# A change to a kernel

A Trainium2 kernel in raw Bass. Each change is traced through the code before it is run; then its result is given, and at the end why.

## The inputs

From the reference program:

~~~python
D_MODEL = 1024
BATCH = 1
SEQ = 1024
DEPTH = 2
CHUNK = 64
N_META = 16
HEAD_DIM = 64
N_GROUPS = 4
GROUP_W = D_MODEL // N_GROUPS
MIX_W = N_GROUPS * GROUP_W
CONV_K = 3
SWA_HEADS = GROUP_W // HEAD_DIM
SWA_KV_HEADS = SWA_HEADS // 2
SWA_GQA = SWA_HEADS // SWA_KV_HEADS
SWA_WINDOW = 128
SWA_WIN_CHUNKS = SWA_WINDOW // CHUNK
ROPE_THETA = 500000.0
ROPE_DIMS = HEAD_DIM // 4
RET_HEADS = GROUP_W // HEAD_DIM
RET_THETA = 10000.0
RET_EPS = 1e-6
RWKV_HEADS = GROUP_W // HEAD_DIM
DECAY_LORA = 32
A_LORA = 32
V_LORA = 32
G_LORA = 64
RWKV_GN_EPS = 64e-5
D_FF = 256 * round(8 * D_MODEL / 3 / 256)
LN_EPS = 1e-5
ALPHA = (2 * DEPTH) ** 0.25
BETA = (8 * DEPTH) ** -0.25
CONV_P = 3 * GROUP_W
SWA_P = SWA_HEADS * HEAD_DIM + 2 * SWA_KV_HEADS * HEAD_DIM
RET_P = 4 * GROUP_W
RWKV_SIZES = (GROUP_W, GROUP_W, GROUP_W, DECAY_LORA, A_LORA, G_LORA)
RWKV_P = sum(RWKV_SIZES)
IN_SIZES = (CONV_P, SWA_P, RET_P, RWKV_P)
IN_P = sum(IN_SIZES)
~~~

The reference program's inputs, by name, type and shape:

~~~text
x: float32 [1, 1024, 1024]
meta_tokens: float32 [16, 1024]
ln_in_g: float32 [1024]
ln_in_b: float32 [1024]
w_in: float32 [2, 1024, 3200]
conv_w: float32 [2, 3, 256]
swa_sinks: float32 [2, 4]
rwkv_mu: float32 [2, 896]
rwkv_w0: float32 [2, 256]
rwkv_w_up: float32 [2, 32, 256]
rwkv_a0: float32 [2, 256]
rwkv_a_up: float32 [2, 32, 256]
rwkv_g_up: float32 [2, 64, 256]
rwkv_k_k: float32 [2, 256]
rwkv_k_a: float32 [2, 256]
rwkv_r_k: float32 [2, 4, 64]
rwkv_gn_w: float32 [2, 256]
rwkv_gn_b: float32 [2, 256]
rwkv_v0: float32 [1, 256]
rwkv_v_down: float32 [1, 256, 32]
rwkv_v_up: float32 [1, 32, 256]
w_out: float32 [2, 1024, 1024]
ln1_g: float32 [2, 1024]
ln1_b: float32 [2, 1024]
ffn_w_up: float32 [2, 1024, 5632]
ffn_conv_w: float32 [2, 3, 5632]
ffn_w_down: float32 [2, 2816, 1024]
ln2_g: float32 [2, 1024]
ln2_b: float32 [2, 1024]
~~~

## The kernel

This version passes the check below. Parts that the changes do not touch are left out, as marked.

~~~python
from contextlib import ExitStack
import concourse.bass as bass
import numpy as np
from concourse import mybir
F32 = mybir.dt.float32
ALU = mybir.AluOpType
ACT = mybir.ActivationFunctionType
AX = mybir.AxisListType
DEPTH, D, META, SEQ = 2, 1024, 16, 1024
TOK = META + SEQ
P = 128
KD = D // P
D_FF = 2816
KF = D_FF // P
HD = 64
ALPHA = (2 * DEPTH) ** 0.25
LN_EPS, RET_EPS, GN_EPS = 1e-5, 1e-6, 64e-5
DECAY_SCALE = float(np.exp(-0.5))
TILES = [(0, META)] + [(META + P * j, P) for j in range(SEQ // P)]
NT = len(TILES)
GROUPS = 3
PER_GROUP = NT // GROUPS
CHUNKS = [(0, 348), (348, 348), (696, 344)]
NCH = len(CHUNKS)
SLOTS = 3
NEG = -1e30
IN_TILES = ["r0", "r1", "k0", "k1", "v0", "v1", "lo", "cc0", "cx0", "cb0", "cc1", "cx1", "cb1",
            "rq0", "rq1", "rk0", "rk1", "rv0", "rv1", "rg0", "rg1", "sq0", "sq1", "sk", "sv"]
FEATURES = IN_TILES[:13] + ["lw0", "lw1", "la0", "la1", "lg0", "lg1", "lt", "lv0", "lv1",
                            "ss0", "bo0", "ss1", "bo1"] \
    + IN_TILES[13:21] + ["pq0", "pq1", "pk0", "pk1"] + IN_TILES[21:25] + ["tq0", "tq1", "tk"]
FI = {name: i for i, name in enumerate(FEATURES)}
NF = len(FEATURES)
NUP = 2 * KF
N_IN = len(IN_TILES)
UNIQUE = N_IN + KD + NUP + KF
USES = list(range(N_IN)) + [N_IN + k for _ in range(GROUPS) for k in range(KD)] \
    + [N_IN + KD + m for m in range(NUP)] + [N_IN + KD + NUP + k for _ in range(GROUPS) for k in range(KF)]
NUSE = len(USES)
assert NUSE % SLOTS == 0 and NT % GROUPS == 0
USE_OUT, USE_UP, USE_DOWN = N_IN, N_IN + GROUPS * KD, N_IN + GROUPS * KD + NUP
VECTOR_STEPS = 242
LEVELS = 5
LEVELS_OF = [3] + [LEVELS] * (NT - 1)
LEVEL_BASE = [sum(LEVELS_OF[j % 2:j:2]) for j in range(NT)]
NLEV_OF = [sum(LEVELS_OF[b::2]) for b in range(2)]
RWKV_LAG = 9
CHAIN = 2 * (NT - 1)
C_SIZES = dict(ident=128, ones=128, permS=128, permR=128, maskML=256, lvl=LEVELS * 128, m2=128, m2T=128,
               i64=64, reset=TOK, alphaI=128, dmask=512, qdec=256, kdec=256, kdecM=256, glen=4, swmask=192,
               eps=3, one=1)
C_AT = {}
for _n, _s in C_SIZES.items():
    C_AT[_n] = sum(C_SIZES[m] for m in C_AT)
NC_COLS = sum(C_SIZES.values())
P_SIZES = dict(mu=7, w0=2, a0=2, v0=2, k_k=2, k_a=2, r_k=2, gn_w=2, gn_b=2, conv=6, ffn=3 * NUP, sink=4,
               up=256, vdown=64, vup=256)
P_AT = {}
for _n, _s in P_SIZES.items():
    P_AT[_n] = sum(P_SIZES[m] for m in P_AT)
NP_COLS = sum(P_SIZES.values())
ROWS, RW = 18, TOK + 2
MIXER_END = KD * TOK
STAGE = 6400
def staggered(tile_program, count, lag):
    live = []
    started = rounds = 0
    while live or started < count:
        if started < count and rounds == started * lag:
            live.append(tile_program(started))
            started += 1
        live = [prog for prog in live if next(prog, "ended") != "ended"]
        rounds += 1
def build(nc, x, meta, weights, params, lnp, consts, tables, out, stop=99):
    with ExitStack() as ctx:
        def sb(name, cols):
            return ctx.enter_context(nc.sbuf_tensor(name, [P, cols], F32))
        def sem(name):
            return ctx.enter_context(nc.semaphore(name))
# ... lines 80 to 86 left out
        mixT = pool_[:, 0:MIXER_END].rearrange("p (k t) -> p k t", k=KD)
        rows = pool_[:, MIXER_END:MIXER_END + ROWS * RW].rearrange("p (k t) -> p k t", k=ROWS)
# ... lines 89 to 93 left out
        def flat_rows(r, n):
            return pool_[:, MIXER_END + r * RW:MIXER_END + r * RW + n]
        def c(name, n=None):
            a = C_AT[name]
            return con[:, a:a + (n or C_SIZES[name])]
        def pc(name, i=0):
            a = P_AT[name] + i
            return par[:, a:a + 1]
        def row(r, a=0, n=TOK):
            return rows[:, r, 2 + a:2 + a + n]
        ident = c("ident")
        psum = ctx.enter_context(nc.psum_tensor("psum", [P, 8, 512], F32))
        def bank(b):
            return psum[:, b, :]
        at = [0]
        def small_cols(n):
            at[0] += n
            return small[:, at[0] - n:at[0]]
# ... lines 112 to 118 left out
        mx, nm, rsum, es, den, rden = (small_cols(4) for _ in range(6))
        sk4 = small_cols(4)
        def st(a, n):
            return stage[:, a:a + n]
        def rwkv_set(buf):
            return dict(
                BK=buf[:, 0:512].rearrange("p (t m k) -> p t m k", t=2, m=2),
                Vt=buf[:, 512:768],
                X=buf[:, 768:1280].rearrange("p (h k) -> p h k", h=4),
                S1=buf[:, 1280:2304].rearrange("p (h m s) -> p h m s", h=4, m=2),
                S2=buf[:, 2304:3328].rearrange("p (h m s) -> p h m s", h=4, m=2),
                TT=buf[:, 3328:4352].rearrange("p (h m s) -> p h m s", h=4, m=2),
                Y1=buf[:, 4352:4864].rearrange("p (h s) -> p h s", h=4),
                AU=buf[:, 4864:5376].rearrange("p (h s) -> p h s", h=4),
                GT=buf[:, 5376:5632].rearrange("p (c t k) -> p c t k", c=2, t=2),
                Fs=buf[:, 5632:5888].rearrange("p (c t k) -> p c t k", c=2, t=2),
                ET=buf[:, 5888:6144].rearrange("p (t s) -> p t s", t=2))
        rw = [rwkv_set(st(0, 6144)), rwkv_set(pool_[:, 2 * TOK:2 * TOK + 6144])]
        Zb = st(6144, 256).rearrange("p (b t k) -> p b t k", b=2, t=2)
        rKt, rVt = st(0, 256), st(256, 256)
        rSM = st(512, 512).rearrange("p (h s) -> p h s", h=4)
        rS = st(1024, 128).rearrange("p (t k) -> p t k", t=2)
        Vs = st(0, NT * P).rearrange("p (j k) -> p j k", j=NT)
        SC = st(1152, 1024).rearrange("p (h s) -> p h s", h=4)
        PR = st(2176, 1024).rearrange("p (h s) -> p h s", h=4)
        PT = st(3200, 1024).rearrange("p (m h s) -> p m h s", m=2, h=4)
        Os = st(4224, 256)
# ... lines 146 to 149 left out
        N = dict(
# ... lines 151 to 161 left out
            a_rope=3, a_init=1, a_vt=NCH, a_vtc=NCH, a_sc=NT, a_scm=NT, a_max=NT, a_exp=NT, a_es=NT, a_rden=NT,
# ... lines 163 to 168 left out
        S = {name: sem(name) for name in N}
# ... lines 170 to 173 left out
        def apart(eng, value):
            eng.compute_val(value)
            eng.wait_ge(s_in, 48)
            return value
        def slot_read(i, eng, L):
            if i < USE_OUT:
                eng.wait_ge(S["feat_mm"], L * N["feat_mm"] + NCH * (FI[IN_TILES[i]] + 1))
            elif USE_UP <= i < USE_DOWN:
                eng.wait_ge(S["up_mm"], L * N["up_mm"] + NCH * (i - USE_UP + 1))
            else:
                ph, i0, K = (0, USE_OUT, KD) if i < USE_UP else (1, USE_DOWN, KF)
                gi, k = divmod(i - i0, K)
                if k == K - 1:
                    eng.wait_ge(S["tok_mm"], L * N["tok_mm"] + ph * NT + (gi + 1) * PER_GROUP)
                else:
                    eng.wait_ge(S["tok_k"], L * N["tok_k"] + ph * GROUPS * (KD - 1) + gi * (K - 1) + k + 1)
# ... lines 190 to 278 left out
        def _(a):
# ... lines 280 to 288 left out
            with a.Fori(0, DEPTH) as L:
                def evac(name, r, func=ACT.Copy, bias=None, parts=P, dst=None):
                    for ch, (t0, n) in enumerate(CHUNKS):
                        a.wait_ge(S["feat_mm"], L * N["feat_mm"] + FI[name] * NCH + ch + 1)
                        d = row(r, t0, n) if dst is None else dst[:, t0:t0 + n]
                        kw = {} if bias is None else dict(bias=bias[:parts])
                        act(d[:parts], psum[:parts, ch, :n], func, **kw).then_inc(S["feat_ready"], 1)
                def heads_out(j, n, *banks):
                    for hh, b in enumerate(banks):
                        ins = act(Ybuf[:n, j * 256:(j + 1) * 256].rearrange("p (t h k) -> p t h k", t=2, h=2)[:, :, hh],
                                  b[:n, 0:128].rearrange("p (t k) -> p t k", t=2), ACT.Copy)
                    return ins
# ... lines 301 to 397 left out
                for j, (t0, n) in enumerate(TILES):
                    a.wait_ge(S["r_tr"], L * N["r_tr"] + j + 1)
                    act(rVt[:n], bank(4)[:n, 0:256], ACT.Copy).then_inc(S["r_vc"], 1)
                    a.wait_ge(S["r_o"], L * N["r_o"] + j + 1)
                    heads_out(j, n, bank(7), bank(4)).then_inc(S["r_oc"], 1)
                a.wait_ge(S["r_oc"], L * N["r_oc"] + NT)
                act(flat_rows(0, NT * 256), Ybuf, ACT.Square).then_inc(S["r_sq"], 1)
                a.wait_ge(S["r_ssq"], L * N["r_ssq"] + 1)
                act(s2, s1, ACT.Sqrt, bias=eps_ret, scale=1.0 / HD).then_inc(S["r_sd"], 1)
                if stop <= 3:
                    return
# ... lines 409 to 415 left out
                for b in range(NCH):
                    js = range(4 * b, min(4 * b + 4, NT))
                    a.wait_ge(S["a_vt"], L * N["a_vt"] + b + 1)
                    for j in js:
                        n = TILES[j][1]
                        ins = act(Vs[:n, j, :], bank(3 + b)[:n, (j % 4) * P:(j % 4 + 1) * P], ACT.Copy)
                    ins.then_inc(S["a_vtc"], 1)
                for j, (t0, n) in enumerate(TILES):
                    a.wait_ge(S["a_max"], L * N["a_max"] + j + 1)
                    for h in range(4):
                        ins = act(PR[:n, h, :], SC[:n, h, :], ACT.Exp, bias=nm[:n, h:h + 1],
                                  accum_out=rsum[:n, h:h + 1])
                    ins.then_inc(S["a_exp"], 1)
                    act(es[:n], sk4[:n], ACT.Exp).then_inc(S["a_es"], 1)
                    a.wait_ge(S["a_pt"], L * N["a_pt"] + j + 1)
                    for m in range(2):
                        ins = act(PT[:, m, :, :n], bank(5 + m).rearrange("p (h s) -> p h s", h=4)[:, :, :n], ACT.Copy)
                    ins.then_inc(S["a_ptc"], 1)
                    a.wait_ge(S["a_oT"], L * N["a_oT"] + j + 1)
                    act(mixT[:, 2:4, t0:t0 + n],
                                      bank(7)[:, 256:512].rearrange("p (t s) -> p t s", t=2)[:, :, :n], ACT.Copy).then_inc(S["a_mix"], 1)
                if stop <= 4:
                    return
                def ln_part(ph, q):
                    t0, n = TILES[q]
                    i = ph * NT + q
                    a.wait_ge(S["ln_mv"], L * N["ln_mv"] + i + 1)
                    act(sd[:n], mv[:n, 1:2], ACT.Sqrt, bias=eps_ln[:n]).then_inc(S["ln_sd"], 1)
                    a.wait_ge(S["ln_T"], L * N["ln_T"] + i + 1)
                    for b in range(2):
                        ins = act(hT[:, 4 * b:4 * b + 4, t0:t0 + n],
                                  bank(6 + b).rearrange("p (k t) -> p k t", k=4)[:, :, :n], ACT.Copy)
                    ins.then_inc(S["ln_hT"], 1)
# ... lines 449 to 468 left out
        def _(pe):
# ... lines 470 to 480 left out
            with pe.Fori(0, DEPTH) as L:
# ... lines 482 to 484 left out
                def at(value, few=False):
                    return apart(pe, value) if narrow[0] or few else value
                def next_slot():
                    i = use[0]
                    use[0] += 1
                    pe.wait_ge(S[f"slot{i % SLOTS}_loaded"], L * N[f"slot{i % SLOTS}_loaded"] + 16 * (i // SLOTS + 1))
                    return slots[:, i % SLOTS, :]
                def chunk_free(f, ready):
                    if f >= NCH:
                        pe.wait_ge(S[ready], L * N[ready] + f - NCH + 1)
                def feature(name, pairs, parts=P):
                    for ch, (t0, n) in enumerate(CHUNKS):
                        chunk_free(FI[name] * NCH + ch, "feat_ready")
                        for k, (lhsT, rhs) in enumerate(pairs):
                            ins = mm(psum[:parts, ch, :n], lhsT, rhs[:, t0:t0 + n], start=k == 0,
                                     stop=k == len(pairs) - 1)
                        ins.then_inc(S["feat_mm"], 1)
                    return ins
                def projection_in(name):
                    w = next_slot()
                    for ch, (t0, n) in enumerate(CHUNKS):
                        chunk_free(FI[name] * NCH + ch, "feat_ready")
                        for k in range(KD):
                            ins = mm(psum[:, ch, :n], w[:, k * P:(k + 1) * P], hT[:, k, t0:t0 + n],
                                     start=k == 0, stop=k == KD - 1)
                        ins.then_inc(S["feat_mm"], 1)
# ... lines 511 to 532 left out
                def transpose(dst, src, n):
                    return pe.transpose(dst, src, ident[:n, :n])
# ... lines 535 to 551 left out
                    def scores(lhs_row, b, hh):
                        pb = 64 * hh
                        for ct in range(2):
                            dst = bank(b).rearrange("p (t m s) -> p t m s", t=2, m=2)[:n, ct, :, :n]
                            ins = mm(dst, rows[pb:pb + 64, lhs_row + ct, 2 + t0:2 + t0 + n],
                                     rows[pb:pb + 64, ct:ct + 8:7, 2 + t0:2 + t0 + n], start=True, stop=True)
                        return ins
# ... lines 559 to 626 left out
                    def y_out(h):
                        return bank(b0 + 2 + h % 2)[:, 256 * (h % 2) + h // 2 * HD:256 * (h % 2) + (h // 2 + 1) * HD]
# ... lines 629 to 675 left out
                for j, (t0, n) in enumerate(TILES):
                    narrow[0] = j == 0
                    if j:
                        pe.wait_ge(S["r_state"], at(L * N["r_state"] + j))
                        pe.wait_ge(S["r_oc"], at(L * N["r_oc"] + j))
                    for ct in range(2):
                        transpose(bank(3)[:n, ct * P:(ct + 1) * P], row(2 + ct, t0, n), P)
                        ins = transpose(bank(4)[:n, ct * P:(ct + 1) * P], row(4 + ct, t0, n), P)
                    ins.then_inc(S["r_tr"], 1)
                    if j:
                        pe.wait_ge(S["r_sm"], at(L * N["r_sm"] + j))
                    for h in range(4):
                        ct, pb = h // 2, 64 * (h % 2)
                        ins = mm(bank(5 + h % 2)[:n, ct * P:ct * P + n], rows[pb:pb + 64, 2 + ct, 2 + t0:2 + t0 + n],
                                 rows[pb:pb + 64, ct, 2 + t0:2 + t0 + n], start=True, stop=True)
                    ins.then_inc(S["r_sc"], 1)
                    pe.wait_ge(S["r_kc"], at(L * N["r_kc"] + j + 1))
                    pe.wait_ge(S["r_vc"], at(L * N["r_vc"] + j + 1))
                    pe.wait_ge(S["r_sm"], at(L * N["r_sm"] + j + 1))
                    for h in range(4):
                        ct, pb = h // 2, 64 * (h % 2)
                        o = bank(7 - 3 * (h % 2))[:n, ct * HD:(ct + 1) * HD]
                        ins = mm(o, rSM[:n, h, :n], rVt[:n, h * HD:(h + 1) * HD], start=True, stop=j == 0)
                        if j:
                            ins = mm(o,
                                     rows[pb:pb + 64, 12 + ct, 2 + t0:2 + t0 + n], rS[pb:pb + 64, ct, :],
                                     start=False, stop=True)
                    ins.then_inc(S["r_o"], 1)
                    for h in range(4):
                        ct, pb = h // 2, 64 * (h % 2)
                        ins = mm(bank(3)[pb:pb + 64, ct * HD:(ct + 1) * HD], rKt[:n, h * HD:(h + 1) * HD],
                                 rVt[:n, h * HD:(h + 1) * HD], start=True, stop=True)
                    ins.then_inc(S["r_kv"], 1)
                narrow[0] = True
# ... lines 710 to 724 left out
                for b in range(NCH):
                    for j in range(4 * b, min(4 * b + 4, NT)):
                        t0, n = TILES[j]
                        ins = transpose(bank(3 + b)[:n, (j % 4) * P:(j % 4 + 1) * P], row(3, t0, n), P)
                    ins.then_inc(S["a_vt"], 1)
                narrow[0] = True
                pe.wait_ge(S["a_rope"], at(L * N["a_rope"] + 3))
                pe.wait_ge(S["a_vtc"], at(L * N["a_vtc"] + NCH))
                for j, (t0, n) in enumerate(TILES):
                    narrow[0] = j == 0
                    if j:
                        pe.wait_ge(S["a_scm"], at(L * N["a_scm"] + j))
                    for h in range(4):
# ... lines 738 to 740 left out
                        dst = bank(3 + h // 2)[:n]
# ... lines 742 to 745 left out
                        if j > 1:
                            ins = mm(dst[:, o + 64:o + 256], q, rows[kv:kv + 64, 2, 2 + t0 - 64:2 + t0 + P],
                                     start=True, stop=True)
                    ins.then_inc(S["a_sc"], 1)
                    pe.wait_ge(S["a_exp"], at(L * N["a_exp"] + j + 1))
                    if j:
                        pe.wait_ge(S["a_ptc"], at(L * N["a_ptc"] + j))
                    for m in range(2):
                        for h in range(4):
                            ins = transpose(bank(5 + m)[:, h * P:h * P + n], PR[:n, h, m * P:(m + 1) * P], n)
                    ins.then_inc(S["a_pt"], 1)
                    pe.wait_ge(S["a_ptc"], at(L * N["a_ptc"] + j + 1))
                    if j:
                        pe.wait_ge(S["a_mix"], at(L * N["a_mix"] + j))
                    for h in range(4):
                        kv = 64 * (h // 2)
                        dst = bank(7)[:n, h * HD:(h + 1) * HD]
                        ins = mm(dst, PT[:META, 0, h, :n], Vs[:META, 0, kv:kv + 64], start=True, stop=j == 0)
                        if j > 1:
                            mm(dst, PT[64:128, 0, h, :n], Vs[64:128, j - 1, kv:kv + 64], start=False, stop=False)
                        if j:
                            ins = mm(dst, PT[:, 1, h, :n], Vs[:, j, kv:kv + 64], start=False, stop=True)
                    ins.then_inc(S["a_o"], 1)
                    pe.wait_ge(S["a_on"], at(L * N["a_on"] + j + 1))
                    for ct in range(2):
                        ins = transpose(bank(7)[:, 256 + ct * P:256 + ct * P + n], Os[:n, ct * P:(ct + 1) * P], n)
                    ins.then_inc(S["a_oT"], 1)
                if stop <= 4:
                    return
                def ln_transposes(ph, q):
                    t0, n = TILES[q]
                    narrow[0] = q == 0
                    i = ph * NT + q
                    pe.wait_ge(S["ln_b"], at(L * N["ln_b"] + i + 1))
                    if i:
                        pe.wait_ge(S["ln_hT"], at(L * N["ln_hT"] + i))
                    for k in range(KD):
                        ins = transpose(psum[:, 6 + k // 4, (k % 4) * P:(k % 4) * P + n],
                                        lnx[:n, q % 2, k * P:(k + 1) * P], n)
                    ins.then_inc(S["ln_T"], 1)
                    narrow[0] = False
# ... lines 787 to 830 left out
        def _(v):
# ... lines 832 to 850 left out
            with v.Fori(0, DEPTH) as L:
                v.wait_ge(S["layer_open"], L * N["layer_open"] + 1)
                steps = [0]
                def step(ins):
                    steps[0] += 1
                    return steps[0]
# ... lines 857 to 913 left out
                    step(v.tensor_copy(PCp[:, ct, 1:2], m7[:, META - 1:META]).then_inc(S["vec"], 1))
                    step(v.tensor_copy(PCp[:, ct, 2:18], m7[:, META + 63::64]).then_inc(S["vec"], 1))
# ... lines 916 to 995 left out
                def b36(t):
                    return t[:, :, None].broadcast_to([P, 36, HD])
                v.wait_ge(S["w_yc"], L * N["w_yc"] + NT)
                k = step(v.tensor_reduce(s1, Y3, AX.X, ALU.add).then_inc(S["vec"], 1))
# ... lines 1000 to 1028 left out
                for ct in range(2):
                    step(tt(row(12 + ct, 0, META), row(ct, 0, META), qd[:, ct, 0:META], ALU.mult).then_inc(S["vec"], 1))
                    tt(row(12 + ct)[:, META:].rearrange("p (c s) -> p c s", s=P),
                                    row(ct)[:, META:].rearrange("p (c s) -> p c s", s=P),
                                    qd[:, ct, None, :].broadcast_to([P, NT - 1, P]), ALU.mult).then_inc(S["r_qd"], 1)
                k = step(v.memset(Ybuf[:, 0:256], 0.0).then_inc(S["vec"], 1))
                v.wait_ge(S["vec"], L * N["vec"] + k)
                dm = c("dmask").rearrange("p (h s) -> p h s", h=4)
                for j, (t0, n) in enumerate(TILES):
                    v.wait_ge(S["r_tr"], L * N["r_tr"] + j + 1)
                    tt(rKt[:n], bank(3)[:n, 0:256], c("kdec" if j else "kdecM")[:n], ALU.mult).then_inc(S["r_kc"], 1)
                    v.wait_ge(S["r_sc"], L * N["r_sc"] + j + 1)
                    for hh in range(2):
                        ins = tt(rSM[:n, hh::2, :n],
                                 bank(5 + hh)[:, 0:256].rearrange("p (t s) -> p t s", t=2)[:n, :, :n],
                                 dm[:n, hh::2, :n], ALU.mult)
                    ins.then_inc(S["r_sm"], 1)
                    v.wait_ge(S["r_kv"], L * N["r_kv"] + j + 1)
                    kv = bank(3)[:, 0:128].rearrange("p (t k) -> p t k", t=2)
                    if j == 0:
                        v.tensor_copy(rS, kv).then_inc(S["r_state"], 1)
                    else:
                        v.wait_ge(S["r_state"], L * N["r_state"] + j)
                        for ct in range(2):
                            ins = stt(rS[:, ct], rS[:, ct], con[:, C_AT["glen"] + ct:C_AT["glen"] + ct + 1],
                                      kv[:, ct], ALU.mult, ALU.add)
                        ins.then_inc(S["r_state"], 1)
                v.wait_ge(S["r_sq"], L * N["r_sq"] + 1)
                v.tensor_reduce(s1, flat_rows(0, NT * 256).rearrange("p (g k) -> p g k", k=HD),
                                              AX.X, ALU.add).then_inc(S["r_ssq"], 1)
                v.wait_ge(S["r_sd"], L * N["r_sd"] + 1)
                k = step(v.reciprocal(s3, s2).then_inc(S["vec"], 1))
                v.wait_ge(S["vec"], L * N["vec"] + k)
                tt(Y3, Y3, b36(s3), ALU.mult).then_inc(S["r_norm"], 1)
                for j, (t0, n) in enumerate(TILES):
                    v.wait_ge(S["r_oT"], L * N["r_oT"] + j + 1)
                    tt(mixT[:, 4:6, t0:t0 + n],
                                     bank(3 + j % 2)[:, 0:256].rearrange("p (t s) -> p t s", t=2)[:, :, :n],
                                     rows[:, 6:8, 2 + t0:2 + t0 + n], ALU.mult).then_inc(S["r_mix"], 1)
                if stop <= 3:
                    return
                v.wait_ge(S["tab_loaded"], L * N["tab_loaded"] + 64)
                v.memset(SC, NEG).then_inc(S["a_init"], 1)
                for i, name in enumerate(["tq0", "tq1", "tk"]):
                    v.wait_ge(S["feat_ready"], L * N["feat_ready"] + NCH * (FI[name] + 1))
                    p_ = row(4 + i % 2)
                    k = step(tt(row(i), row(i), row(6), ALU.mult).then_inc(S["vec"], 1))
                    k = step(tt(p_, p_, row(7), ALU.mult).then_inc(S["vec"], 1))
                    v.wait_ge(S["vec"], L * N["vec"] + k)
                    tt(row(i), row(i), p_, ALU.add).then_inc(S["a_rope"], 1)
                v.wait_ge(S["a_init"], L * N["a_init"] + 1)
                for j, (t0, n) in enumerate(TILES):
                    v.wait_ge(S["a_sc"], L * N["a_sc"] + j + 1)
                    if j:
                        v.wait_ge(S["a_exp"], L * N["a_exp"] + j)
                        v.wait_ge(S["a_es"], L * N["a_es"] + j)
                    ps = psum[:n, 3:5, :].rearrange("p b (h s) -> p (b h) s", h=2)
                    ins = ts(SC[:n, :, 0:META], ps[:, :, 0:META], HD ** -0.5, None, ALU.mult)
                    if j:
                        o = 128 if j == 1 else 64
                        w = 256 - o
                        for h in range(4):
                            ins = stt(SC[:n, h, o:], ps[:, h, o:], HD ** -0.5, c("swmask")[:n, 192 - w:],
                                      ALU.mult, ALU.add)
                    ins.then_inc(S["a_scm"], 1)
                    v.wait_ge(S["a_scm"], L * N["a_scm"] + j + 1)
                    k = step(v.tensor_reduce(mx[:n], SC[:n], AX.X, ALU.max).then_inc(S["vec"], 1))
                    v.wait_ge(S["vec"], L * N["vec"] + k)
                    sink = par[:n, P_AT["sink"]:P_AT["sink"] + 4]
                    k = step(tt(mx[:n], mx[:n], sink, ALU.max).then_inc(S["vec"], 1))
                    v.wait_ge(S["vec"], L * N["vec"] + k)
                    k = step(ts(nm[:n], mx[:n], -1.0, None, ALU.mult).then_inc(S["vec"], 1))
                    v.wait_ge(S["vec"], L * N["vec"] + k)
                    tt(sk4[:n], sink, nm[:n], ALU.add).then_inc(S["a_max"], 1)
                    v.wait_ge(S["a_exp"], L * N["a_exp"] + j + 1)
                    v.wait_ge(S["a_es"], L * N["a_es"] + j + 1)
                    k = step(tt(den[:n], rsum[:n], es[:n], ALU.add).then_inc(S["vec"], 1))
                    v.wait_ge(S["vec"], L * N["vec"] + k)
                    v.reciprocal(rden[:n], den[:n]).then_inc(S["a_rden"], 1)
                    v.wait_ge(S["a_rden"], L * N["a_rden"] + j + 1)
                    v.wait_ge(S["a_o"], L * N["a_o"] + j + 1)
                    if j:
                        v.wait_ge(S["a_oT"], L * N["a_oT"] + j)
                    tt(Os[:n].rearrange("p (h k) -> p h k", h=4),
                                    bank(7)[:n, 0:256].rearrange("p (h k) -> p h k", h=4),
                                    rden[:n, :, None].broadcast_to([n, 4, HD]), ALU.mult).then_inc(S["a_on"], 1)
                if stop <= 4:
                    return
                v.wait_ge(S["a_mix"], L * N["a_mix"] + NT)
                v.memset(rows[:, 14:ROWS, 0:2], 0.0).then_inc(S["pads"], 1)
                def layer_norm(ph, q):
                    t0, n = TILES[q]
# ... lines 1121 to 1167 left out
def constants():
    con = np.zeros((P, NC_COLS), np.float64)
    def put(name, a):
        a = np.asarray(a, np.float64).reshape(a.shape[0], -1)
        con[:a.shape[0], C_AT[name]:C_AT[name] + a.shape[1]] = a
# ... lines 1173 to 1212 left out
    put("eps", np.tile([LN_EPS, RET_EPS, GN_EPS], (P, 1)))
    put("one", np.ones((P, 1)))
    pos = np.arange(TOK, dtype=np.float32)
    def rope(dim, theta):
        inv = (1.0 / (np.float32(theta) ** (np.arange(0, dim, 2, dtype=np.float32) / np.float32(dim)))).astype(np.float32)
        ang = (pos[None, :] * inv[:, None]).astype(np.float32).astype(np.float64)
        return np.cos(ang), np.sin(ang)
# ... lines 1220 to 1227 left out
def lay_out(i):
    a = {k: np.asarray(v) for k, v in i.items()}
    G = 256
# ... lines 1231 to 1235 left out
        tag, ct = (name, 0) if name in ("lo", "sk", "sv") else (name[:-1], int(name[-1]))
# ... lines 1237 to 1246 left out
    def put(name, v):
        p[:, :v.shape[1], P_AT[name]:P_AT[name] + v.shape[2]] = v
    def cols(v):
        return v.reshape(DEPTH, -1, P).transpose(0, 2, 1)
# ... lines 1251 to 1267 left out
def kernel(**inputs):
    import concourse.bacc as bacc
    from concourse.bass_utils import run_bass_kernel_spmd
    nc = bacc.Bacc("TRN2", target_bir_lowering=False, num_devices=1)
    arrays = {f"in_{k}": np.ascontiguousarray(v) for k, v in lay_out(inputs).items()}
    args = [nc.dram_tensor(k, v.shape, F32, kind="ExternalInput").ap() for k, v in arrays.items()]
    out = nc.dram_tensor("out_0", (1, SEQ, D), F32, kind="ExternalOutput").ap()
    build(nc, *args, out)
    r = run_bass_kernel_spmd(nc, [arrays], core_ids=[0])
    return r.results[0]["out_0"]
~~~

## The check

Each version is built for the chip and then run in the instruction-level simulator with its race detector on. The run must end, and the outputs must be finite and agree with the reference within bounds. A version can fail by a data race, a semaphore race, a deadlock, NaN or inf, wrong values, a read of memory that it has not written, or a refusal by the build. The simulator fills memory that was never written with NaN and refuses most reads of bytes that still belong to an earlier tile. The race detector takes semaphore waits and drains, with what follows from them, as order. Queue order serves between TensorE's matmuls and transposes, except in the row-tile case below; on another engine it does not order a compute instruction's write after an earlier compute instruction's read, whatever the distance. It also counts as data races, when nothing orders them, two engines on one PSUM bank and 32-partition quadrant, reads included; two matmuls from different row tiles of one tiling mode into one bank and quadrant; and two Pool instructions in which different Q7 cores both read or both write the same 16 partitions, the cores being counted from each operand's start partition. A wait on an engine's compute instruction covers its earlier compute instructions. Most reads of SBUF or PSUM bytes last written under another tensor's name are refused, padding included.

## Change 1, to the kernel above

~~~diff
--- before.py
+++ after.py
@@ -62,12 +62,12 @@
 ROWS, RW = 18, TOK + 2
 MIXER_END = KD * TOK
 STAGE = 6400
-def staggered(tile_program, count, lag):
+def staggered(tile_program, count, lag, newer_first=False):
     live = []
     started = rounds = 0
     while live or started < count:
         if started < count and rounds == started * lag:
-            live.append(tile_program(started))
+            live.insert(0 if newer_first else len(live), tile_program(started))
             started += 1
         live = [prog for prog in live if next(prog, "ended") != "ended"]
         rounds += 1
@@ -116,8 +116,7 @@
         rstd = small_cols(1)
         PCp = small_cols(36).rearrange("p (t c) -> p t c", t=2)
         s1, s2, s3 = small_cols(36), small_cols(36), small_cols(36)
-        mx, nm, rsum, es, den, rden = (small_cols(4) for _ in range(6))
-        sk4 = small_cols(4)
+        mx3, nm3, rsum3, es3, den3, rden3, sk43 = ([small_cols(4) for _ in range(3)] for _ in range(7))
         def st(a, n):
             return stage[:, a:a + n]
         def rwkv_set(buf):
@@ -135,14 +134,16 @@
                 ET=buf[:, 5888:6144].rearrange("p (t s) -> p t s", t=2))
         rw = [rwkv_set(st(0, 6144)), rwkv_set(pool_[:, 2 * TOK:2 * TOK + 6144])]
         Zb = st(6144, 256).rearrange("p (b t k) -> p b t k", b=2, t=2)
-        rKt, rVt = st(0, 256), st(256, 256)
-        rSM = st(512, 512).rearrange("p (h s) -> p h s", h=4)
-        rS = st(1024, 128).rearrange("p (t k) -> p t k", t=2)
+        rKt = [st(1024 * b, 256) for b in range(2)]
+        rVt = [st(1024 * b + 256, 256) for b in range(2)]
+        rSM = [st(1024 * b + 512, 512).rearrange("p (h s) -> p h s", h=4) for b in range(2)]
+        rS = st(2048, 128).rearrange("p (t k) -> p t k", t=2)
         Vs = st(0, NT * P).rearrange("p (j k) -> p j k", j=NT)
-        SC = st(1152, 1024).rearrange("p (h s) -> p h s", h=4)
-        PR = st(2176, 1024).rearrange("p (h s) -> p h s", h=4)
-        PT = st(3200, 1024).rearrange("p (m h s) -> p m h s", m=2, h=4)
-        Os = st(4224, 256)
+        sets = [st(NT * P, 3072), flat_rows(8, 3072), flat_rows(11, 3072)]
+        SC = [t[:, 0:1024].rearrange("p (h s) -> p h s", h=4) for t in sets]
+        PR = [t[:, 1024:2048].rearrange("p (h s) -> p h s", h=4) for t in sets]
+        PT = [t[:, 2048:3072].rearrange("p (m h s) -> p m h s", m=2, h=4) for t in sets]
+        Os = [st(4224 + 256 * b, 256) for b in range(2)]
         lnx = st(0, 2048).rearrange("p (b d) -> p b d", b=2)
         lngb = st(2048, 2048).rearrange("p (b d) -> p b d", b=2)
         tmpG = st(4096, TOK)
@@ -159,7 +160,7 @@
             w_cent=1, w_sq=1, w_ssq=1, w_sd=1, w_norm=1, w_yT=NT, w_yTc=NT, w_mix=2,
             r_rope=4, r_qd=2, r_tr=NT, r_vc=NT, r_kc=NT, r_sc=NT, r_sm=NT, r_kv=NT, r_state=NT, r_o=NT, r_oc=NT,
             r_sq=1, r_ssq=1, r_sd=1, r_norm=1, r_oT=NT, r_mix=NT,
-            a_rope=3, a_init=1, a_vt=NCH, a_vtc=NCH, a_sc=NT, a_scm=NT, a_max=NT, a_exp=NT, a_es=NT, a_rden=NT,
+            a_rope=3, a_init=3, a_vt=NCH, a_vtc=NCH, a_sc=NT, a_scm=NT, a_max=NT, a_exp=NT, a_es=NT, a_rden=NT,
             a_pt=NT, a_ptc=NT, a_o=NT, a_on=NT, a_oT=NT, a_mix=NT,
             tok_mm=2 * NT, ln_mv=2 * NT, ln_sd=2 * NT, ln_x=2 * NT, ln_g=2 * NT, ln_b=2 * NT, ln_T=2 * NT,
             ln_hT=2 * NT, u_conv=KF, g_conv=KF, g_silu=KF, glu=KF, layer_open=1, out_done0=16 * ((NT - 1) // 2), out_done1=16 * (NT // 2),
@@ -395,11 +396,15 @@
                     if i >= 2:
                         a.wait_ge(S["r_rope"], L * N["r_rope"] + i - 1)
                     evac(name, 10 + i % 2)
-                for j, (t0, n) in enumerate(TILES):
-                    a.wait_ge(S["r_tr"], L * N["r_tr"] + j + 1)
-                    act(rVt[:n], bank(4)[:n, 0:256], ACT.Copy).then_inc(S["r_vc"], 1)
+                def retention_tile(j):
+                    t0, n = TILES[j]
+                    a.wait_ge(S["r_kc"], L * N["r_kc"] + j + 1)
+                    act(rVt[j % 2][:n], bank(j % 3)[:n, 256:512], ACT.Copy).then_inc(S["r_vc"], 1)
+                    yield
                     a.wait_ge(S["r_o"], L * N["r_o"] + j + 1)
-                    heads_out(j, n, bank(7), bank(4)).then_inc(S["r_oc"], 1)
+                    b = 3 + 2 * (j % 2)
+                    heads_out(j, n, bank(b)[:, 256:], bank(b + 1)[:, 256:]).then_inc(S["r_oc"], 1)
+                staggered(retention_tile, NT, 1, newer_first=True)
                 a.wait_ge(S["r_oc"], L * N["r_oc"] + NT)
                 act(flat_rows(0, NT * 256), Ybuf, ACT.Square).then_inc(S["r_sq"], 1)
                 a.wait_ge(S["r_ssq"], L * N["r_ssq"] + 1)
@@ -420,20 +425,30 @@
                         n = TILES[j][1]
                         ins = act(Vs[:n, j, :], bank(3 + b)[:n, (j % 4) * P:(j % 4 + 1) * P], ACT.Copy)
                     ins.then_inc(S["a_vtc"], 1)
-                for j, (t0, n) in enumerate(TILES):
+                def attention_tile(j):
+                    t0, n = TILES[j]
+                    SC_, PR_, PT_, nm, rsum, es, sk4 = (t[j % 3] for t in (SC, PR, PT, nm3, rsum3, es3, sk43))
                     a.wait_ge(S["a_max"], L * N["a_max"] + j + 1)
+                    if j >= 3:
+                        a.wait_ge(S["a_pt"], L * N["a_pt"] + j - 2)
                     for h in range(4):
-                        ins = act(PR[:n, h, :], SC[:n, h, :], ACT.Exp, bias=nm[:n, h:h + 1],
+                        ins = act(PR_[:n, h, :], SC_[:n, h, :], ACT.Exp, bias=nm[:n, h:h + 1],
                                   accum_out=rsum[:n, h:h + 1])
                     ins.then_inc(S["a_exp"], 1)
                     act(es[:n], sk4[:n], ACT.Exp).then_inc(S["a_es"], 1)
+                    yield
                     a.wait_ge(S["a_pt"], L * N["a_pt"] + j + 1)
+                    if j >= 3:
+                        a.wait_ge(S["a_o"], L * N["a_o"] + j - 2)
                     for m in range(2):
-                        ins = act(PT[:, m, :, :n], bank(5 + m).rearrange("p (h s) -> p h s", h=4)[:, :, :n], ACT.Copy)
+                        ins = act(PT_[:, m, :, :n], bank(5 + m).rearrange("p (h s) -> p h s", h=4)[:, :, :n], ACT.Copy)
                     ins.then_inc(S["a_ptc"], 1)
+                    yield
+                    yield
                     a.wait_ge(S["a_oT"], L * N["a_oT"] + j + 1)
-                    act(mixT[:, 2:4, t0:t0 + n],
-                                      bank(7)[:, 256:512].rearrange("p (t s) -> p t s", t=2)[:, :, :n], ACT.Copy).then_inc(S["a_mix"], 1)
+                    act(mixT[:, 2:4, t0:t0 + n], bank(0)[:, 0:256].rearrange("p (t s) -> p t s", t=2)[:, :, :n],
+                        ACT.Copy).then_inc(S["a_mix"], 1)
+                staggered(attention_tile, NT, 1)
                 if stop <= 4:
                     return
                 def ln_part(ph, q):
@@ -673,39 +688,44 @@
                     feature(name, [(c("permR"), row(i))])
                 pe.wait_ge(S["r_rope"], at(L * N["r_rope"] + 4))
                 pe.wait_ge(S["r_qd"], at(L * N["r_qd"] + 2))
-                for j, (t0, n) in enumerate(TILES):
-                    narrow[0] = j == 0
-                    if j:
-                        pe.wait_ge(S["r_state"], at(L * N["r_state"] + j))
-                        pe.wait_ge(S["r_oc"], at(L * N["r_oc"] + j))
+                def retention_tile(j):
+                    t0, n = TILES[j]
+                    few = j == 0
+                    rKt_, rVt_, rSM_ = rKt[j % 2], rVt[j % 2], rSM[j % 2]
+                    kvb, scb = j % 3, 3 + 2 * (j % 2)
+                    if j >= 3:
+                        pe.wait_ge(S["r_state"], at(L * N["r_state"] + j - 2, few))
+                    if j >= 2:
+                        pe.wait_ge(S["r_oc"], at(L * N["r_oc"] + j - 1, few))
                     for ct in range(2):
-                        transpose(bank(3)[:n, ct * P:(ct + 1) * P], row(2 + ct, t0, n), P)
-                        ins = transpose(bank(4)[:n, ct * P:(ct + 1) * P], row(4 + ct, t0, n), P)
+                        transpose(bank(kvb)[:n, ct * P:(ct + 1) * P], row(2 + ct, t0, n), P)
+                        ins = transpose(bank(kvb)[:n, 256 + ct * P:256 + (ct + 1) * P], row(4 + ct, t0, n), P)
                     ins.then_inc(S["r_tr"], 1)
-                    if j:
-                        pe.wait_ge(S["r_sm"], at(L * N["r_sm"] + j))
                     for h in range(4):
                         ct, pb = h // 2, 64 * (h % 2)
-                        ins = mm(bank(5 + h % 2)[:n, ct * P:ct * P + n], rows[pb:pb + 64, 2 + ct, 2 + t0:2 + t0 + n],
+                        ins = mm(bank(scb + h % 2)[:n, ct * P:ct * P + n], rows[pb:pb + 64, 2 + ct, 2 + t0:2 + t0 + n],
                                  rows[pb:pb + 64, ct, 2 + t0:2 + t0 + n], start=True, stop=True)
                     ins.then_inc(S["r_sc"], 1)
-                    pe.wait_ge(S["r_kc"], at(L * N["r_kc"] + j + 1))
-                    pe.wait_ge(S["r_vc"], at(L * N["r_vc"] + j + 1))
-                    pe.wait_ge(S["r_sm"], at(L * N["r_sm"] + j + 1))
+                    yield
+                    pe.wait_ge(S["r_kc"], at(L * N["r_kc"] + j + 1, few))
+                    pe.wait_ge(S["r_vc"], at(L * N["r_vc"] + j + 1, few))
+                    pe.wait_ge(S["r_sm"], at(L * N["r_sm"] + j + 1, few))
+                    if j:
+                        pe.wait_ge(S["r_state"], at(L * N["r_state"] + j, few))
                     for h in range(4):
                         ct, pb = h // 2, 64 * (h % 2)
-                        o = bank(7 - 3 * (h % 2))[:n, ct * HD:(ct + 1) * HD]
-                        ins = mm(o, rSM[:n, h, :n], rVt[:n, h * HD:(h + 1) * HD], start=True, stop=j == 0)
+                        o = bank(scb + h % 2)[:n, 256 + ct * HD:256 + (ct + 1) * HD]
+                        ins = mm(o, rSM_[:n, h, :n], rVt_[:n, h * HD:(h + 1) * HD], start=True, stop=j == 0)
                         if j:
-                            ins = mm(o,
-                                     rows[pb:pb + 64, 12 + ct, 2 + t0:2 + t0 + n], rS[pb:pb + 64, ct, :],
+                            ins = mm(o, rows[pb:pb + 64, 12 + ct, 2 + t0:2 + t0 + n], rS[pb:pb + 64, ct, :],
                                      start=False, stop=True)
                     ins.then_inc(S["r_o"], 1)
                     for h in range(4):
                         ct, pb = h // 2, 64 * (h % 2)
-                        ins = mm(bank(3)[pb:pb + 64, ct * HD:(ct + 1) * HD], rKt[:n, h * HD:(h + 1) * HD],
-                                 rVt[:n, h * HD:(h + 1) * HD], start=True, stop=True)
+                        ins = mm(bank(kvb)[pb:pb + 64, ct * HD:(ct + 1) * HD], rKt_[:n, h * HD:(h + 1) * HD],
+                                 rVt_[:n, h * HD:(h + 1) * HD], start=True, stop=True)
                     ins.then_inc(S["r_kv"], 1)
+                staggered(retention_tile, NT, 1, newer_first=True)
                 narrow[0] = True
                 pe.wait_ge(S["r_norm"], at(L * N["r_norm"] + 1))
                 for j, (t0, n) in enumerate(TILES):
@@ -730,15 +750,18 @@
                 narrow[0] = True
                 pe.wait_ge(S["a_rope"], at(L * N["a_rope"] + 3))
                 pe.wait_ge(S["a_vtc"], at(L * N["a_vtc"] + NCH))
-                for j, (t0, n) in enumerate(TILES):
-                    narrow[0] = j == 0
-                    if j:
-                        pe.wait_ge(S["a_scm"], at(L * N["a_scm"] + j))
+                narrow[0] = False
+                def attention_tile(j):
+                    t0, n = TILES[j]
+                    few = j == 0
+                    PR_, PT_, Os_ = PR[j % 3], PT[j % 3], Os[j % 2]
+                    if j >= 2:
+                        pe.wait_ge(S["a_scm"], at(L * N["a_scm"] + j - 1, few))
                     for h in range(4):
                         kv = 64 * (h // 2)
                         q = rows[kv:kv + 64, h % 2, 2 + t0:2 + t0 + n]
                         o = (h % 2) * 256
-                        dst = bank(3 + h // 2)[:n]
+                        dst = bank(1 + 2 * (j % 2) + h // 2)[:n]
                         ins = mm(dst[:, o:o + META], q, rows[kv:kv + 64, 2, 2:2 + META], start=True, stop=True)
                         if j == 1:
                             ins = mm(dst[:, o + 128:o + 256], q, rows[kv:kv + 64, 2, 2 + t0:2 + t0 + P],
@@ -747,29 +770,35 @@
                             ins = mm(dst[:, o + 64:o + 256], q, rows[kv:kv + 64, 2, 2 + t0 - 64:2 + t0 + P],
                                      start=True, stop=True)
                     ins.then_inc(S["a_sc"], 1)
-                    pe.wait_ge(S["a_exp"], at(L * N["a_exp"] + j + 1))
+                    yield
+                    pe.wait_ge(S["a_exp"], at(L * N["a_exp"] + j + 1, few))
                     if j:
-                        pe.wait_ge(S["a_ptc"], at(L * N["a_ptc"] + j))
+                        pe.wait_ge(S["a_ptc"], at(L * N["a_ptc"] + j, few))
                     for m in range(2):
                         for h in range(4):
-                            ins = transpose(bank(5 + m)[:, h * P:h * P + n], PR[:n, h, m * P:(m + 1) * P], n)
+                            ins = transpose(bank(5 + m)[:, h * P:h * P + n], PR_[:n, h, m * P:(m + 1) * P], n)
                     ins.then_inc(S["a_pt"], 1)
-                    pe.wait_ge(S["a_ptc"], at(L * N["a_ptc"] + j + 1))
+                    yield
+                    pe.wait_ge(S["a_ptc"], at(L * N["a_ptc"] + j + 1, few))
                     if j:
-                        pe.wait_ge(S["a_mix"], at(L * N["a_mix"] + j))
+                        pe.wait_ge(S["a_on"], at(L * N["a_on"] + j, few))
                     for h in range(4):
                         kv = 64 * (h // 2)
                         dst = bank(7)[:n, h * HD:(h + 1) * HD]
-                        ins = mm(dst, PT[:META, 0, h, :n], Vs[:META, 0, kv:kv + 64], start=True, stop=j == 0)
+                        ins = mm(dst, PT_[:META, 0, h, :n], Vs[:META, 0, kv:kv + 64], start=True, stop=j == 0)
                         if j > 1:
-                            mm(dst, PT[64:128, 0, h, :n], Vs[64:128, j - 1, kv:kv + 64], start=False, stop=False)
+                            mm(dst, PT_[64:128, 0, h, :n], Vs[64:128, j - 1, kv:kv + 64], start=False, stop=False)
                         if j:
-                            ins = mm(dst, PT[:, 1, h, :n], Vs[:, j, kv:kv + 64], start=False, stop=True)
+                            ins = mm(dst, PT_[:, 1, h, :n], Vs[:, j, kv:kv + 64], start=False, stop=True)
                     ins.then_inc(S["a_o"], 1)
-                    pe.wait_ge(S["a_on"], at(L * N["a_on"] + j + 1))
+                    yield
+                    pe.wait_ge(S["a_on"], at(L * N["a_on"] + j + 1, few))
+                    if j:
+                        pe.wait_ge(S["a_mix"], at(L * N["a_mix"] + j, few))
                     for ct in range(2):
-                        ins = transpose(bank(7)[:, 256 + ct * P:256 + ct * P + n], Os[:n, ct * P:(ct + 1) * P], n)
+                        ins = transpose(bank(0)[:, ct * P:ct * P + n], Os_[:n, ct * P:(ct + 1) * P], n)
                     ins.then_inc(S["a_oT"], 1)
+                staggered(attention_tile, NT, 1)
                 if stop <= 4:
                     return
                 def ln_transposes(ph, q):
@@ -1034,17 +1063,21 @@
                 k = step(v.memset(Ybuf[:, 0:256], 0.0).then_inc(S["vec"], 1))
                 v.wait_ge(S["vec"], L * N["vec"] + k)
                 dm = c("dmask").rearrange("p (h s) -> p h s", h=4)
-                for j, (t0, n) in enumerate(TILES):
+                def retention_tile(j):
+                    t0, n = TILES[j]
+                    kvb, scb = j % 3, 3 + 2 * (j % 2)
                     v.wait_ge(S["r_tr"], L * N["r_tr"] + j + 1)
-                    tt(rKt[:n], bank(3)[:n, 0:256], c("kdec" if j else "kdecM")[:n], ALU.mult).then_inc(S["r_kc"], 1)
+                    tt(rKt[j % 2][:n], bank(kvb)[:n, 0:256], c("kdec" if j else "kdecM")[:n],
+                       ALU.mult).then_inc(S["r_kc"], 1)
                     v.wait_ge(S["r_sc"], L * N["r_sc"] + j + 1)
                     for hh in range(2):
-                        ins = tt(rSM[:n, hh::2, :n],
-                                 bank(5 + hh)[:, 0:256].rearrange("p (t s) -> p t s", t=2)[:n, :, :n],
+                        ins = tt(rSM[j % 2][:n, hh::2, :n],
+                                 bank(scb + hh)[:, 0:256].rearrange("p (t s) -> p t s", t=2)[:n, :, :n],
                                  dm[:n, hh::2, :n], ALU.mult)
                     ins.then_inc(S["r_sm"], 1)
+                    yield
                     v.wait_ge(S["r_kv"], L * N["r_kv"] + j + 1)
-                    kv = bank(3)[:, 0:128].rearrange("p (t k) -> p t k", t=2)
+                    kv = bank(kvb)[:, 0:128].rearrange("p (t k) -> p t k", t=2)
                     if j == 0:
                         v.tensor_copy(rS, kv).then_inc(S["r_state"], 1)
                     else:
@@ -1053,6 +1086,7 @@
                             ins = stt(rS[:, ct], rS[:, ct], con[:, C_AT["glen"] + ct:C_AT["glen"] + ct + 1],
                                       kv[:, ct], ALU.mult, ALU.add)
                         ins.then_inc(S["r_state"], 1)
+                staggered(retention_tile, NT, 1, newer_first=True)
                 v.wait_ge(S["r_sq"], L * N["r_sq"] + 1)
                 v.tensor_reduce(s1, flat_rows(0, NT * 256).rearrange("p (g k) -> p g k", k=HD),
                                               AX.X, ALU.add).then_inc(S["r_ssq"], 1)
@@ -1068,7 +1102,8 @@
                 if stop <= 3:
                     return
                 v.wait_ge(S["tab_loaded"], L * N["tab_loaded"] + 64)
-                v.memset(SC, NEG).then_inc(S["a_init"], 1)
+                for b in range(3):
+                    v.memset(SC[b], NEG).then_inc(S["a_init"], 1)
                 for i, name in enumerate(["tq0", "tq1", "tk"]):
                     v.wait_ge(S["feat_ready"], L * N["feat_ready"] + NCH * (FI[name] + 1))
                     p_ = row(4 + i % 2)
@@ -1076,23 +1111,26 @@
                     k = step(tt(p_, p_, row(7), ALU.mult).then_inc(S["vec"], 1))
                     v.wait_ge(S["vec"], L * N["vec"] + k)
                     tt(row(i), row(i), p_, ALU.add).then_inc(S["a_rope"], 1)
-                v.wait_ge(S["a_init"], L * N["a_init"] + 1)
-                for j, (t0, n) in enumerate(TILES):
+                v.wait_ge(S["a_init"], L * N["a_init"] + 3)
+                def attention_tile(j):
+                    t0, n = TILES[j]
+                    SC_, mx, nm, rsum, es, den, rden, sk4 = (
+                        t[j % 3] for t in (SC, mx3, nm3, rsum3, es3, den3, rden3, sk43))
+                    b = 1 + 2 * (j % 2)
                     v.wait_ge(S["a_sc"], L * N["a_sc"] + j + 1)
-                    if j:
-                        v.wait_ge(S["a_exp"], L * N["a_exp"] + j)
-                        v.wait_ge(S["a_es"], L * N["a_es"] + j)
-                    ps = psum[:n, 3:5, :].rearrange("p b (h s) -> p (b h) s", h=2)
-                    ins = ts(SC[:n, :, 0:META], ps[:, :, 0:META], HD ** -0.5, None, ALU.mult)
+                    if j >= 3:
+                        v.wait_ge(S["a_exp"], L * N["a_exp"] + j - 2)
+                        v.wait_ge(S["a_es"], L * N["a_es"] + j - 2)
+                    ps = psum[:n, b:b + 2, :].rearrange("p b (h s) -> p (b h) s", h=2)
+                    ins = ts(SC_[:n, :, 0:META], ps[:, :, 0:META], HD ** -0.5, None, ALU.mult)
                     if j:
                         o = 128 if j == 1 else 64
                         w = 256 - o
-                        for h in range(4):
-                            ins = stt(SC[:n, h, o:], ps[:, h, o:], HD ** -0.5, c("swmask")[:n, 192 - w:],
-                                      ALU.mult, ALU.add)
+                        ins = stt(SC_[:n, :, o:], ps[:, :, o:], HD ** -0.5,
+                                  c("swmask")[:n, None, 192 - w:].broadcast_to([n, 4, w]), ALU.mult, ALU.add)
                     ins.then_inc(S["a_scm"], 1)
                     v.wait_ge(S["a_scm"], L * N["a_scm"] + j + 1)
-                    k = step(v.tensor_reduce(mx[:n], SC[:n], AX.X, ALU.max).then_inc(S["vec"], 1))
+                    k = step(v.tensor_reduce(mx[:n], SC_[:n], AX.X, ALU.max).then_inc(S["vec"], 1))
                     v.wait_ge(S["vec"], L * N["vec"] + k)
                     sink = par[:n, P_AT["sink"]:P_AT["sink"] + 4]
                     k = step(tt(mx[:n], mx[:n], sink, ALU.max).then_inc(S["vec"], 1))
@@ -1100,6 +1138,8 @@
                     k = step(ts(nm[:n], mx[:n], -1.0, None, ALU.mult).then_inc(S["vec"], 1))
                     v.wait_ge(S["vec"], L * N["vec"] + k)
                     tt(sk4[:n], sink, nm[:n], ALU.add).then_inc(S["a_max"], 1)
+                    yield
+                    yield
                     v.wait_ge(S["a_exp"], L * N["a_exp"] + j + 1)
                     v.wait_ge(S["a_es"], L * N["a_es"] + j + 1)
                     k = step(tt(den[:n], rsum[:n], es[:n], ALU.add).then_inc(S["vec"], 1))
@@ -1107,11 +1147,13 @@
                     v.reciprocal(rden[:n], den[:n]).then_inc(S["a_rden"], 1)
                     v.wait_ge(S["a_rden"], L * N["a_rden"] + j + 1)
                     v.wait_ge(S["a_o"], L * N["a_o"] + j + 1)
-                    if j:
-                        v.wait_ge(S["a_oT"], L * N["a_oT"] + j)
-                    tt(Os[:n].rearrange("p (h k) -> p h k", h=4),
-                                    bank(7)[:n, 0:256].rearrange("p (h k) -> p h k", h=4),
-                                    rden[:n, :, None].broadcast_to([n, 4, HD]), ALU.mult).then_inc(S["a_on"], 1)
+                    if j >= 2:
+                        v.wait_ge(S["a_oT"], L * N["a_oT"] + j - 1)
+                    tt(Os[j % 2][:n].rearrange("p (h k) -> p h k", h=4),
+                       bank(7)[:n, 0:256].rearrange("p (h k) -> p h k", h=4),
+                       rden[:n, :, None].broadcast_to([n, 4, HD]), ALU.mult).then_inc(S["a_on"], 1)
+                    yield
+                staggered(attention_tile, NT, 1)
                 if stop <= 4:
                     return
                 v.wait_ge(S["a_mix"], L * N["a_mix"] + NT)
~~~

### Trace

1. Hunks in order.
 - `staggered` gains `newer_first`; the default inserts at `len(live)`.
 - Seven small 4-column operands become three copies each, 28 columns to 84.
 - `rKt`, `rVt`, `rSM` are doubled in stage 0:2048 and `rS` moves to 2048:2176. `SC`, `PR`, `PT` get three sets: stage 1152:4224, `flat_rows(8, 3072)`, `flat_rows(11, 3072)`. `Os` is doubled at 4224:4736.
 - `a_init=3`.
 - Activation queue: retention and attention become generators.
 - Tensor queue: the same; retention uses banks `j % 3` and 3..6; attention uses 1..4 for scores, 5/6, 7, and 0.
 - Vector queue: the same, plus three memsets and one merged `stt`.

2. `staggered`. With the default, `live.insert(len(live), ...)` is an append, so other callers keep their order. With `newer_first` and lag 1, round r advances tile r, then tile r-1. The first `next` of tile r runs in round r.

3. Space. Stage: 4224+512 = 4736, below 6400. A row is 1042 columns, so three rows hold 3126, above 3072; the sets end inside rows 10 and 13. `small` grows by 56 columns; its width and some of its other users are left out, so that total cannot be formed.

4. Retention, deadlock. Tensor round r: A(r) waits `r_state` >= r-2 (tile r-3) and `r_oc` >= r-1 (tile r-2); B(r-1) waits `r_kc`, `r_vc`, `r_sm` for tile r-1 and `r_state` >= r-1 (tile r-2).
 The other queues raise all of these by round r-1. Vector round r does A(r) after `r_tr`/`r_sc`, then B(r-1) after `r_kv`. Activation A(r) waits `r_kc`, and B(r-1) waits `r_o`. Round 0 has only A; round 9 has only B(8). No cycle remains.

5. Retention PSUM. Tile 3 returns to bank 0; `r_state >= 1` says that tile 0's kv was consumed. Tile 2 returns to banks 3/4; `r_oc >= 1` says that heads_out(0) finished.
 Do Vector and Activation both read bank `j % 3`? K is read by Vector into `rKt`; Activation reads V only after `r_kc >= j+1`, so the reads are ordered. The kv matmul overwrites columns 0:128 after `r_kc` and `r_vc`.
 Outputs sit at 256:384 of the score banks, and `r_sm` comes first. The Trainium skill's PSUM page says a first matmul clears written bits over the whole bank; here h=0 completes its pair before h=2 starts in that bank, so nothing open is lost.

6. Retention row tiles. Scores with pb=0 go to `scb`, pb=64 to `scb+1`; the 64-row `rS` matmuls keep the same pairing, since `o` uses `scb + h % 2`. For tile 0, the K=16 output into bank 4 follows the pb=64 score through `r_sm`, a completion wait. `heads_out` reads `bank(b)[:, 256:]` columns 0:128, which is 256:384: a match.

7. Retention SBUF. Could `rKt[0]` for tile 2 overwrite tile 0's operand while it is being read? B(0) is issued in Tensor round 1, before A(2); Vector waits `r_tr >= 3`, and that wait covers earlier Tensor work. `rSM` is covered likewise through `r_sc`, and `rVt` through `r_kc`. `rS` is rewritten after `r_kv(j)`, which follows the reads of tile j; the next read, tile j+1's, waits `r_state >= j+1`.

8. Edges of retention. Banks 0-2 held rotary features; Tensor waits `r_rope >= 4` and `r_qd`. The feature wait inside that rotary code is left out. On exit, `r_norm` from Vector covers all `r_state` instructions and, through `r_sq`, all `r_oc`, before banks 0-2 take the next projection.

9. Attention, order. Tensor round r: oT(r-3), o(r-2), pt(r-1), sc(r). Vector: normalise(r-2), then scores(r). Activation: mix(r-3), ptc(r-1), exp(r).
 Tensor round r needs `a_on(r-3)`, `a_mix(r-4)`, `a_ptc(r-2)`, `a_exp(r-1)`, `a_scm(r-2)`: all from round r-1 or earlier. Vector round r needs Tensor `a_o(r-2)` and `a_sc(r)`, plus Activation's `a_exp(r-2)`. Activation round r needs only round r of the other two. First, middle and last rounds all drain.

10. Attention PSUM. Scores for tile 2 reuse banks 1/2 after `a_scm >= 1`. Heads 0,1 (row tile 0) go to the first bank and heads 2,3 (row tile 64) to the second. Vector reads `psum[:n, b:b+2]` with b = 1 or 3, the same pair.
 Banks 5/6 wait `a_ptc >= j`; bank 7 waits `a_on >= j`; bank 0 waits `a_mix >= j` for its transposes. The old `a_mix` wait before bank 7 was needed because the transposes lived there; now Vector alone reads bank 7.
 At entry, `a_vtc` frees banks 3-5, and `a_rope >= 3` follows Vector's `feat_ready` wait for `tk`, so 0-2 are evacuated.

11. Attention sets. Tile 3 reuses set 0: `SC` after `a_exp >= 1` and `a_es >= 1`; `PR` after `a_pt >= 1`; `PT` after `a_o >= 1`. `Os[0]` for tile 2 waits `a_oT >= 1`.
 Does exp(3) overwrite `rsum3[0]` before den(0) reads it? exp(3) waits `a_max >= 4`; Vector round 3 comes after normalise(0) of round 2, whose `vec` wait finished den(0). `es` closes the same way; `nm` and `sk4`, which Vector rewrites and Activation reads, close through Vector's waits `a_exp >= 1` and `a_es >= 1`.

12. Masks and unwritten data. All three `SC` sets are memset in full, and `a_init >= 3` waits for them. Tile 0 fills 0:16; tile 1 fills 0:16 and 128:256; later ones 0:16 and 64:256, so stale columns cannot appear. The merged `stt` has shape [n,4,w]; w=128 takes mask columns 64:192 and w=192 takes 0:192, each as before. It has one PSUM tensor input and one from SBUF, which the Trainium skill's PSUM page permits.

13. Rows 8..13 as scratch. Visible retention uses are rows 10/11 (`evac`) and 12/13 (`qd`). Tensor's reads of 12/13 precede `r_oT`, which Vector awaits before the memsets; the evacuated rows were consumed before `r_rope`. Attention's own rows are 0..7. Any table, `Ybuf` placement or next-layer pad dependency on 8..13 lies in omitted lines. On exit, `a_mix >= NT` orders Vector behind the final copies.
 `SC[0]` overlaps `rVt[1]`, part of `rSM[1]` and `rS`; Vector's rS reads precede `r_norm`, and its later `r_oT` wait follows Tensor's wait on it.

14. Counters. Each attention tile still makes four `vec` steps (reduce, max, negate, den), so `VECTOR_STEPS` holds at 242. Each semaphore keeps one incrementing engine, in tile order; only `a_init` changes its count, and N follows. `narrow[0]` stays True after retention and False after attention.

15. Forecast: a pass is expected. The riskiest new access is the reuse of rows 8..13 for softmax sets, closed on the printed side by the `r_oT` and `a_init` waits. The remaining doubt is the unseen width of `small` and unseen users of those rows.

Verdict before the run: it passes the check (chance of passing: 79 in 100).

### Result

The version passed the check.

## Why change 1 passed

A near version failed with a data race:

~~~text
PsumBankConflict: PSUM bank conflict (core 0): Activation READ(psum) and the earlier DVE READ(psum) both use PSUM bank 0, partitions 0-31, and nothing orders them: the earlier instruction is DVE instruction #315 and engine Activation is only synchronized with DVE instructions through #313.
Prior Instruction I-10329 : DVE TensorTensor wait:S[r_tr]>=R[DVE_tmp_9795] out=[dt.float32@stage_set:[[6400, 16], [1, 256]]] in=[dt.float32@psum_set:[[4096, 16], [1, 256]], dt.float32@con_set+3920:[[4376, 16], [1, 256]]] op=AluOpType.mult  update:S[r_kc]++1
[cut]
~~~

From that version to this one:

~~~diff
--- before.py
+++ after.py
@@ -399,5 +399,5 @@
                 def retention_tile(j):
                     t0, n = TILES[j]
-                    a.wait_ge(S["r_tr"], L * N["r_tr"] + j + 1)
+                    a.wait_ge(S["r_kc"], L * N["r_kc"] + j + 1)
                     act(rVt[j % 2][:n], bank(j % 3)[:n, 256:512], ACT.Copy).then_inc(S["r_vc"], 1)
                     yield
~~~

The riskiest place is retention's move of K and V into one PSUM bank per tile. Before the change, Vector read K from `bank(3)` and Activation read V from `bank(4)`, so `r_tr` alone was enough for both. Now Vector reads `bank(kvb)[:n, 0:256]` and Activation reads `bank(j % 3)[:n, 256:512]`: different columns of the same bank and quadrant.

Activation's `a.wait_ge(S["r_kc"], L * N["r_kc"] + j + 1)` keeps this right. Vector raises `r_kc` when its K read completes, and it had itself waited for `r_tr`, so one wait covers both the transposes and that read.

The near version waited for `r_tr` instead. Its message names the pair: a DVE TensorTensor with 16 partitions and 256 columns that updates `r_kc`, and an Activation read of bank 0. Bank 0 with 16 partitions is tile 0. Activation was synchronized only through DVE #313, while the read was #315.

The deciding rule stands in the check and the message: two engines on one bank and quadrant conflict, reads included. The Trainium skill's PSUM page agrees and says that such collisions return wrong data.

The trace in hindsight. The forecast was right. Step 5 decided it: Activation reads V "only after `r_kc >= j+1`". Step 15 nevertheless ranked the reuse of rows 8..13 as riskier.

Step 9, "needs only round r of the other two", is false: exp(r) waits for pt(r-3) and ptc(r-1) for o(r-4), both from Tensor round r-2. Being older, they add no cycle.

Step 13, "part of rSM[1]", is false: `SC[0]` spans 1152:2176 and contains all of `rSM[1]`, 1536:2048. It also overlaps 1152:1280 of `rKt[1]`, which the list omits; the `r_oT` wait orders these too.

Steps 3, 8 and 13 left the width of `small`, the feature wait and other row users to omitted lines; the pass settles those for the simulator. A chip was not run.

To carry over. When a change packs operands for two engines into different columns of one PSUM bank and quadrant, check that semaphore waits or drains, with what follows from them, order one engine's read after the other's; a shared wait on the producer does not order two reads.
